# Adaptive-norm modulation matmul: split-precision path replaced by plain fp32 over four PSUM column groups

A Trainium2 kernel in raw Bass, reviewed for correctness before it was run.

## The reference

~~~python
import math
import jax, jax.numpy as jnp
from jax import lax
import numpy as np
D_MODEL = 1024
BATCH = 1
SEQ = 512
DEPTH = 1
DEC_BATCH = 8
DEC_SEQ = 1
PAST_LEN = 2048
PAGE_SIZE = 128
HEAD_DIM = 64
N_HEADS = 8
N_KV_HEADS = 2
GROUP = N_HEADS // N_KV_HEADS
ATTN_WIDTH = N_HEADS * HEAD_DIM
KV_WIDTH = N_KV_HEADS * HEAD_DIM
POOL_WIDTH = D_MODEL - ATTN_WIDTH
POOL_WINDOWS = (2, 4, 8, 16)
POOL_GROUP = POOL_WIDTH // len(POOL_WINDOWS)
POOL_BUF = max(POOL_WINDOWS) - 1
IN_WIDTH = ATTN_WIDTH + 2 * KV_WIDTH + POOL_WIDTH
WINDOW = 128
ATTN_BLOCK = 128
N_BUCKETS = 32
MAX_EXACT = 16
REL_MAX_DIST = 128
N_EXPERTS = 32
TOP_K = 4
D_FF = D_MODEL
SWIGLU_LIMIT = 7.0
SWIGLU_ALPHA = 1.702
MOE_BLOCK = 128
EPS = 1e-6
NEG_INF = -1e30
kernel_name = "hybrid_swa_pool_moe_adaln_step"
def rms_norm(x, g):
    xf = x.astype(jnp.float32)
    y = xf * lax.rsqrt(jnp.mean(xf * xf, axis=-1, keepdims=True) + EPS)
    return (y * g.astype(jnp.float32)).astype(x.dtype)
def modulate(x, shift, scale):
    return x * (1 + scale[:, None, :]) + shift[:, None, :]
def modulation(c, w_ada, b_ada):
    return jnp.split(jax.nn.silu(c) @ w_ada + b_ada, 6, axis=-1)
def t5_bucket(rel):
    n = jnp.maximum(rel, 0)
    nf = jnp.maximum(n, 1).astype(jnp.float32)
    large = MAX_EXACT + (jnp.log(nf / MAX_EXACT) / math.log(REL_MAX_DIST / MAX_EXACT)
                         * (N_BUCKETS - MAX_EXACT)).astype(jnp.int32)
    large = jnp.minimum(large, N_BUCKETS - 1)
    return jnp.where(n < MAX_EXACT, n, large)
def attend(q, k, v, rel, valid, sinks, rel_table):
    s = jnp.einsum('...qkgd,...skd->...kgqs', q, k).astype(jnp.float32) * (HEAD_DIM ** -0.5)
    bias = rel_table[t5_bucket(rel)].astype(jnp.float32)
    bias = bias.reshape(rel.shape + (N_KV_HEADS, GROUP)).transpose(2, 3, 0, 1)
    s = jnp.where(valid[..., None, None, :, :], s + bias, NEG_INF)
    sink = jnp.broadcast_to(sinks.astype(jnp.float32).reshape(N_KV_HEADS, GROUP, 1, 1),
                            s.shape[:-1] + (1,))
    p = jax.nn.softmax(jnp.concatenate([s, sink], axis=-1), axis=-1)[..., :-1]
    return jnp.einsum('...kgqs,...skd->...qkgd', p.astype(v.dtype), v)
def swa_prompt(q, k, v, sinks, rel_table):
    B, S = q.shape[:2]
    nblk = S // ATTN_BLOCK
    qb = q.reshape(B, nblk, ATTN_BLOCK, N_KV_HEADS, GROUP, HEAD_DIM)
    kb = k.reshape(B, nblk, ATTN_BLOCK, N_KV_HEADS, HEAD_DIM)
    vb = v.reshape(B, nblk, ATTN_BLOCK, N_KV_HEADS, HEAD_DIM)
    def band(t):
        prev = jnp.concatenate([jnp.zeros_like(t[:, :1]), t[:, :-1]], axis=1)
        return jnp.concatenate([prev, t], axis=2)
    qi = jnp.arange(ATTN_BLOCK, dtype=jnp.int32)[:, None]
    si = jnp.arange(2 * ATTN_BLOCK, dtype=jnp.int32)[None, :]
    rel = qi + ATTN_BLOCK - si
    kpos = (jnp.arange(nblk, dtype=jnp.int32)[:, None] - 1) * ATTN_BLOCK + si
    valid = ((rel >= 0) & (rel < WINDOW))[None] & (kpos >= 0)[:, None, :]
    out = attend(qb, band(kb), band(vb), rel, valid, sinks, rel_table)
    return out.reshape(B, S, ATTN_WIDTH)
def swa_sample(q, k_new, v_new, cache_k, cache_v, sinks, rel_table):
    Bd, T = q.shape[:2]
    W = cache_k.shape[1]
    kk = jnp.concatenate([cache_k, k_new], axis=1)
    vv = jnp.concatenate([cache_v, v_new], axis=1)
    rel = jnp.arange(T, dtype=jnp.int32)[:, None] + W - jnp.arange(W + T, dtype=jnp.int32)[None, :]
    valid = (rel >= 0) & (rel < WINDOW)
    out = attend(q, kk, vv, rel, valid, sinks, rel_table)
    return out.reshape(Bd, T, ATTN_WIDTH), kk[:, -W:], vv[:, -W:]
def pool_mixer(ext, pos0, w_pool, pool_scale):
    B, L, C = ext.shape
    T = L - POOL_BUF
    e32 = ext.astype(jnp.float32)
    cs = jnp.concatenate([jnp.zeros((B, 1, C), jnp.float32), jnp.cumsum(e32, axis=1)], axis=1)
    hi = cs[:, POOL_BUF + 1:]
    u = e32[:, POOL_BUF:]
    pos = pos0 + jnp.arange(T, dtype=jnp.int32)
    outs = []
    for g, w in enumerate(POOL_WINDOWS):
        sl = slice(g * POOL_GROUP, (g + 1) * POOL_GROUP)
        lo = cs[:, POOL_BUF + 1 - w: POOL_BUF + 1 - w + T, sl]
        cnt = jnp.minimum(pos + 1, w).astype(jnp.float32)[None, :, None]
        d = (hi[..., sl] - lo) / cnt - u[..., sl]
        outs.append(d.astype(ext.dtype) @ w_pool[g])
    return jnp.concatenate(outs, axis=-1) * pool_scale
def moe_ffn(h, w_router, b_router, w1, b1, w2, b2):
    N, D = h.shape
    logits = (h @ w_router + b_router).astype(jnp.float32)
    topv, topi = lax.top_k(logits, TOP_K)
    gates = jax.nn.softmax(topv, axis=-1)
    NK = N * TOP_K
    flat_e = topi.reshape(NK)
    flat_g = gates.reshape(NK)
    flat_t = jnp.repeat(jnp.arange(N, dtype=jnp.int32), TOP_K)
    order = jnp.argsort(flat_e)
    se, st, sg = flat_e[order], flat_t[order], flat_g[order]
    counts = jnp.bincount(flat_e, length=N_EXPERTS)
    starts = jnp.cumsum(counts) - counts
    padded = (counts + MOE_BLOCK - 1) // MOE_BLOCK * MOE_BLOCK
    pad_end = jnp.cumsum(padded)
    pad_start = pad_end - padded
    dest = pad_start[se] + (jnp.arange(NK, dtype=jnp.int32) - starts[se])
    n_blocks = -(-NK // MOE_BLOCK) + N_EXPERTS
    P = n_blocks * MOE_BLOCK
    buf_t = jnp.zeros((P,), jnp.int32).at[dest].set(st)
    buf_g = jnp.zeros((P,), jnp.float32).at[dest].set(sg)
    block_e = jnp.minimum(jnp.searchsorted(pad_end, jnp.arange(n_blocks, dtype=jnp.int32) * MOE_BLOCK,
                                           side='right'), N_EXPERTS - 1)
    def run_block(args):
        tok, e = args
        xb = h[tok]
        gu = xb @ w1[e] + b1[e]
        gate, up = gu[:, :D_FF], gu[:, D_FF:]
        gate = jnp.minimum(gate, SWIGLU_LIMIT)
        up = jnp.clip(up, -SWIGLU_LIMIT, SWIGLU_LIMIT)
        act = (up + 1) * (gate * jax.nn.sigmoid(SWIGLU_ALPHA * gate))
        return act @ w2[e] + b2[e]
    out = lax.map(run_block, (buf_t.reshape(n_blocks, MOE_BLOCK), block_e)).reshape(P, D)
    out = out * buf_g[:, None].astype(out.dtype)
    return jnp.zeros_like(h).at[buf_t].add(out)
def mixer_inputs(x, shift, scale, norm_mix, w_in, q_norm, k_norm):
    B, T, _ = x.shape
    h = modulate(rms_norm(x, norm_mix), shift, scale)
    z = h @ w_in
    q, k, v, u = jnp.split(z, [ATTN_WIDTH, ATTN_WIDTH + KV_WIDTH, ATTN_WIDTH + 2 * KV_WIDTH], axis=-1)
    q = rms_norm(q.reshape(B, T, N_KV_HEADS, GROUP, HEAD_DIM), q_norm)
    k = rms_norm(k.reshape(B, T, N_KV_HEADS, HEAD_DIM), k_norm)
    v = v.reshape(B, T, N_KV_HEADS, HEAD_DIM)
    return q, k, v, u
def block_output(x, attn, pool, gate_mix, shift_ffn, scale_ffn, gate_ffn, w_out, norm_ffn,
                 w_router, b_router, w1, b1, w2, b2):
    x = x + gate_mix[:, None, :] * (jnp.concatenate([attn, pool], axis=-1) @ w_out)
    h = modulate(rms_norm(x, norm_ffn), shift_ffn, scale_ffn)
    B, T, D = h.shape
    y = moe_ffn(h.reshape(B * T, D), w_router, b_router, w1, b1, w2, b2).reshape(B, T, D)
    return x + gate_ffn[:, None, :] * y
def setup_inputs(seed: int = 0) -> dict:
    key = jax.random.key(seed)
    ks = jax.random.split(key, 26)
    def nrm(k, shape, scale):
        return jax.random.normal(k, shape, jnp.float32) * scale
    W_BUF = min(WINDOW, PAST_LEN)
    D = D_MODEL
    return {
        'x_prompt': nrm(ks[0], (BATCH, SEQ, D), 1.0),
        'x_sample': nrm(ks[1], (DEC_BATCH, DEC_SEQ, D), 1.0),
        'cache_k': nrm(ks[2], (DEPTH, DEC_BATCH, W_BUF, N_KV_HEADS, HEAD_DIM), 1.0),
        'cache_v': nrm(ks[3], (DEPTH, DEC_BATCH, W_BUF, N_KV_HEADS, HEAD_DIM), 1.0),
        'state_pool': nrm(ks[4], (DEPTH, DEC_BATCH, POOL_BUF, POOL_WIDTH), 1.0),
        'c_prompt': nrm(ks[5], (BATCH, D), 1.0),
        'c_sample': nrm(ks[6], (DEC_BATCH, D), 1.0),
        'rel_bias': nrm(ks[7], (N_BUCKETS, N_HEADS), 0.5),
        'norm_mix': 1.0 + nrm(ks[8], (DEPTH, D), 0.1),
        'w_ada': nrm(ks[9], (DEPTH, D, 6 * D), D ** -0.5),
        'b_ada': nrm(ks[10], (DEPTH, 6 * D), 0.02),
        'w_in': nrm(ks[11], (DEPTH, D, IN_WIDTH), D ** -0.5),
        'q_norm': 1.0 + nrm(ks[12], (DEPTH, HEAD_DIM), 0.1),
        'k_norm': 1.0 + nrm(ks[13], (DEPTH, HEAD_DIM), 0.1),
        'sinks': nrm(ks[14], (DEPTH, N_HEADS), 1.0),
        'w_pool': nrm(ks[15], (DEPTH, len(POOL_WINDOWS), POOL_GROUP, POOL_GROUP), POOL_GROUP ** -0.5),
        'pool_scale': 0.5 + nrm(ks[16], (DEPTH, POOL_WIDTH), 0.1),
        'w_out': nrm(ks[17], (DEPTH, D, D), D ** -0.5),
        'norm_ffn': 1.0 + nrm(ks[18], (DEPTH, D), 0.1),
        'w_router': nrm(ks[19], (DEPTH, D, N_EXPERTS), D ** -0.5),
        'b_router': nrm(ks[20], (DEPTH, N_EXPERTS), 0.01),
        'w1': nrm(ks[21], (DEPTH, N_EXPERTS, D, 2 * D_FF), D ** -0.5),
        'b1': nrm(ks[22], (DEPTH, N_EXPERTS, 2 * D_FF), 0.01),
        'w2': nrm(ks[23], (DEPTH, N_EXPERTS, D_FF, D), D_FF ** -0.5),
        'b2': nrm(ks[24], (DEPTH, N_EXPERTS, D), 0.01),
    }
def reference(x_prompt, x_sample, cache_k, cache_v, state_pool, c_prompt, c_sample, rel_bias,
              norm_mix, w_ada, b_ada, w_in, q_norm, k_norm, sinks, w_pool, pool_scale, w_out,
              norm_ffn, w_router, b_router, w1, b1, w2, b2):
    xp, xs = x_prompt, x_sample
    S = xp.shape[1]
    w_keep_p = min(WINDOW, S)
    nkp, nvp, npp, nks, nvs, nps = [], [], [], [], [], []
    for l in range(DEPTH):
        sh_m, sc_m, g_m, sh_f, sc_f, g_f = modulation(c_prompt, w_ada[l], b_ada[l])
        q, k, v, u = mixer_inputs(xp, sh_m, sc_m, norm_mix[l], w_in[l], q_norm[l], k_norm[l])
        attn = swa_prompt(q, k, v, sinks[l], rel_bias)
        ext = jnp.concatenate([jnp.zeros((u.shape[0], POOL_BUF, POOL_WIDTH), u.dtype), u], axis=1)
        pool = pool_mixer(ext, 0, w_pool[l], pool_scale[l])
        nkp.append(k[:, -w_keep_p:])
        nvp.append(v[:, -w_keep_p:])
        npp.append(ext[:, -POOL_BUF:])
        xp = block_output(xp, attn, pool, g_m, sh_f, sc_f, g_f, w_out[l], norm_ffn[l],
                          w_router[l], b_router[l], w1[l], b1[l], w2[l], b2[l])
        sh_m, sc_m, g_m, sh_f, sc_f, g_f = modulation(c_sample, w_ada[l], b_ada[l])
        q, k, v, u = mixer_inputs(xs, sh_m, sc_m, norm_mix[l], w_in[l], q_norm[l], k_norm[l])
        attn, k_win, v_win = swa_sample(q, k, v, cache_k[l], cache_v[l], sinks[l], rel_bias)
        ext = jnp.concatenate([state_pool[l], u], axis=1)
        pool = pool_mixer(ext, PAST_LEN, w_pool[l], pool_scale[l])
        nks.append(k_win)
        nvs.append(v_win)
        nps.append(ext[:, -POOL_BUF:])
        xs = block_output(xs, attn, pool, g_m, sh_f, sc_f, g_f, w_out[l], norm_ffn[l],
                          w_router[l], b_router[l], w1[l], b1[l], w2[l], b2[l])
    return (xp, xs, jnp.stack(nkp), jnp.stack(nvp), jnp.stack(npp),
            jnp.stack(nks), jnp.stack(nvs), jnp.stack(nps))
_drawn_inputs = setup_inputs
def setup_inputs(seed=0):
    import zlib
    import numpy as np
    out = dict(_drawn_inputs(seed))
    spreads = {}
    factors = {'b1': 8.0, 'b2': 8.0}
    for name, (base, spread) in spreads.items():
        noise = np.random.default_rng([zlib.crc32(name.encode()), seed]).standard_normal(out[name].shape)
        drawn = base * np.exp(spread * noise) if base else spread * noise
        out[name] = __import__('jax').numpy.asarray(drawn.astype(out[name].dtype))
    for name, factor in factors.items():
        out[name] = (out[name] * factor).astype(out[name].dtype)
    return out
~~~

## The kernel before

This version passed the check below.

Parts that the change does not touch are left out, as marked.

~~~python
from contextlib import ExitStack
import numpy as np
import concourse.bass as bass
from concourse import mybir
from concourse.alu_op_type import AluOpType as ALU
ACT = mybir.ActivationFunctionType
AX_X = mybir.AxisListType.X
F32, F32R, BF16, I32, U32 = (mybir.dt.float32, mybir.dt.float32r, mybir.dt.bfloat16, mybir.dt.int32,
                             mybir.dt.uint32)
P = 128
D = 1024
SEQ, NS = 512, 8
TOK = SEQ + NS
HD, NH, NKV, GROUP = 64, 8, 2, 4
AW, KVW, PW = 512, 128, 512
IN_W = AW + 2 * KVW + PW
WINDOWS = (2, 4, 8, 16)
BUF = 15
NE, TOPK, DFF = 32, 4, 1024
LIMIT, ALPHA, EPS, NEG = 7.0, 1.702, 1e-6, -1e30
TP = SEQ // P
TT = TP + 1
ROWS = [P] * TP + [NS]
KC = D // P
SL = P
NOVER = (TOK * TOPK) // (SL + 1)
NPASS = NE + NOVER
NCOL = NPASS + 2
assert NOVER % 4 == 0
BLOCKS = -(-TOK // SL)
TCOL = BLOCKS * NE + 1
OOB = 1 << 20
LINE = 3 * P - 1
UNITS, W1_UNITS = 12, 8
HL = 4
ADA_SLOTS = 3
# ... lines 37 to 42 left out
def build(nc, i, o):
    m = Record()
    m.i, m.o = i, o
    with ExitStack() as ctx:
        def sem(name):
            return ctx.enter_context(nc.semaphore(name))
        m.sem = sem
        def dram(name, shape, dt):
            return nc.dram_tensor(name, shape, dt).ap()
# ... lines 52 to 60 left out
        m.bank = [ctx.enter_context(nc.psum_tensor(f"bank{b}", [P, 512], F32)) for b in range(8)]
# ... lines 62 to 91 left out
        kept_end = kept[0]
        raw0 = (kept_end + 63) // 64 * 64
        SLOT = 2048 * 4
        m.raw = at("raw", [P, UNITS, 2048], F32, raw0)
        wproj0 = raw0 + 7 * SLOT
        m.w_in = at("w_in_sb", [P, KC, IN_W], F32, wproj0)
        m.w_out = at("w_out_sb", [P, KC, D], F32, wproj0)
        m.Kc = at("Kc", [P, NS, P], F32, raw0 + 6 * SLOT)
        m.relrep = at("relrep", [NE + 1, NH, P], F32, raw0 + 6 * SLOT)
        m.Vc = at("Vc", [P, NS, P], F32, raw0 + 6 * SLOT + 4096)
        H0 = raw0 + UNITS * SLOT
        s3 = raw0 + 3 * SLOT
        m.w_pool = at("w_pool_sb", [P, 4, P], F32, s3)
        m.sp = at("sp", [NS * BUF, PW], F32, s3 + 2048)
        m.spT = at("spT", [P, 4, NS, BUF], F32, s3 + 4096)
        m.oh_line = at("oh_line_sb", [NE + 1, 3 * P], F32, s3 + 6144)
        m.vrow = at("vrow", [12, P], F32, s3 + 7680)
        m.line = at("line", [P, NH, LINE], F32, raw0 + 4 * SLOT)
        m.wlo = at("wlo", [P, ADA_SLOTS, 2048], F32R, raw0)
        m.whi = at("whi", [P, 2, 2048], F32R, s3 + 2048)
        m.bada = at("bada", [9, D], F32, raw0 + 4 * SLOT + 12288)
        m.crow = at("crow", [9, D], F32, raw0 + 4 * SLOT + 12288)
        m.xs = at("xs", [P, TT, D], F32, H0)
        m.hT = at("hT", [P, KC, TOK], F32, H0 + 20480)
        m.mixT = at("mixT", [P, KC, TOK], F32, H0 + 20480)
        m.zero = at("zero", [P, D], F32, H0 + 37120)
        m.qT = at("qT", [P, 4, TOK], F32, H0 + 37120)
        m.kT = at("kT", [P, NKV, TOK], F32, H0 + 45440)
        m.vt = at("vt", [P, TT, KVW], F32, H0 + 49600)
        m.U = at("U", [P, 4, BUF + SEQ], F32, H0 + 52160)
        m.Us = at("Us", [P, 4, NS], F32, H0 + 60608)
        m.xn = at("xn", [P, 2, D], F32, H0 + 60736)
# ... lines 124 to 132 left out
        m.sT = at("sT", [P, 64], F32, H0 + 77120)
        m.P64 = at("P64", [64, P], F32, H0 + 77376)
        m.PTs = at("PTs", [P, 64], F32, H0 + 77888)
        m.attn = at("attn", [P, NH * HD], F32, H0 + 81216)
        m.sq = at("sq", [P, 640], F32, H0 + 83264)
        m.qn = at("qn", [P, 512], F32, H0 + 85824)
        m.kd = at("kd", [P, NKV, 2, HD], F32, H0 + 87872)
        m.la = at("la", [P, BUF + SEQ], F32, H0 + 83264)
        m.lb = at("lb", [P, BUF + SEQ], F32, H0 + 85376)
        m.dT = at("dT", [P, SEQ], F32, H0 + 87488)
        m.s2_s = at("s2_s", [NS, D], F32, H0 + 83264)
        m.bb_hi = at("bb_hi", [NE, 3 * D], F32R, H0 + 89600)
        m.c2 = at("c2", [P, KC, P], F32R, H0 + 89600)
        m.gm_bc = at("gm_bc", [P, D], F32, H0 + 89600)
        m.g2_bc = at("g2_bc", [P, D], F32, H0 + 93696)
        m.s2_bc = at("s2_bc", [P, D], F32, H0 + 97792)
        m.nf = at("nf", [9, D], F32, H0 + 97792)
        m.mrow = at("mrow", [9, 2, 512], F32, H0 + 101888)
        m.ulast = at("ulast", [BUF, PW], F32, H0 + 101888)
        m.uslast = at("uslast", [NS, PW], F32, H0 + 81216)
        m.w_router = at("w_router_sb", [P, KC, NE], F32, H0 + 87488)
        m.oh_s = at("oh_s_sb", [NE + 1, P + 1], F32, H0 + 105984)
        m.relb = at("relb", [NE + 1, NH], F32, H0 + 106528)
        m.rel64 = at("rel64", [NE + 1, NS, NH], F32, H0 + 106560)
        m.kn = at("kn", [P, 2, KVW], F32, H0 + 105984)
        m.h2T = at("h2T", [P, KC, P], F32, H0 + 37120)
        m.junk = at("junk", [P, D], F32, H0 + 41216)
        r_at = [H0 + 45440]
# ... lines 161 to 197 left out
        m.aTh = at("aTh", [P, KC, P], F32R, H0 + 77824)
        m.aTl = at("aTl", [P, KC, P], F32R, H0 + 81920)
        m.gate = at("gate", [P, 512], F32, H0 + 86016)
        m.up = at("up", [P, 512], F32, H0 + 88064)
# ... lines 202 to 205 left out
        m.idx_g = at("idx_g", [P, 1], I32, H0 + 107040)
        m.yf = at("yf", [P, TT, D], F32, raw0)
        m.gf = at("gf", [P, 2, D], F32, raw0 + 40960)
        assert H0 + 107072 <= nc.sbuf_usable_end
        m.h2d = dram("h2d", [TOK, D], F32)
# ... lines 211 to 221 left out
def head(nc, m):
    i, o, bank, sem = m.i, m.o, m.bank, m.sem
    sems = []
    def signal(name):
        sems.append(nc.alloc_semaphore(name=name))
        return sems[-1]
    s = Record()
    s.bada_in = signal("bada_in")
    s.nf_in = signal("nf_in")
    s.mt_tr = signal("mt_tr")
    s.modT_ready = signal("modT_ready")
    s.us_rows = signal("us_rows")
    s.us_tr = signal("us_tr")
    s.gate_in = signal("gate_in")
    s.pay_ready = signal("pay_ready")
    s.ada_hi = signal("ada_hi")
    s.ada_lo = signal("ada_lo")
    s.c2_ready = signal("c2_ready")
    s.vecs_in = signal("vecs_in")
    s.c_in = signal("c_in")
    s.small_in = signal("small_in")
    s.bb_in = signal("bb_in")
    s.win_in = signal("win_in")
    s.wout_in = signal("wout_in")
    s.kv_in = signal("kv_in")
    s.newkv_in = signal("newkv_in")
    s.ident_ready = signal("ident_ready")
    s.zeros_ready = signal("zeros_ready")
    s.zero_out = signal("zero_out")
    s.vecs_tr = signal("vecs_tr")
# ... lines 252 to 261 left out
    s.xT_dve = signal("xT_dve")
    s.ada_used = signal("ada_used")
    s.g1_ready = signal("g1_ready")
    s.hT_half = signal("hT_half")
# ... lines 266 to 268 left out
    s.line_ready = signal("line_ready")
    s.skew_out = signal("skew_out")
    s.bias_in = signal("bias_in")
    s.bias64_tr = signal("bias64_tr")
    s.bias64_ready = signal("bias64_ready")
    s.bb_hi_done = signal("bb_hi_done")
    s.bb_lo_done = signal("bb_lo_done")
    s.bb_out = signal("bb_out")
    s.z_ready = signal("z_ready")
    s.sq_ready = signal("sq_ready")
# ... lines 279 to 367 left out
    ADA = 24
    CHUNKS = ADA // 2
    WHOLE = 8
# ... lines 371 to 373 left out
    def load_unit(sp, e, u):
# ... lines 375 to 381 left out
        else:
            f = 2 * (u - W1_UNITS)
            src = w2[ds(e), f * P:(f + 2) * P, :].rearrange("e (k p) n -> p (e k) n", k=2)
            sp.dma_start(m.raw[:, u, :].rearrange("p (k n) -> p k n", k=2), src).then_inc(m.raw_in[u], 16)
    m.load_unit = load_unit
    with nc.Block() as block:
        @block.sync
        def _(sp):
# ... lines 390 to 394 left out
            def load_ada(n):
                c, half = n // 2, n % 2
                if n >= ADA_SLOTS:
                    sp.wait_ge(s.ada_used, n - ADA_SLOTS + 1)
                src = i["w_ada"][0, half * 512:(half + 1) * 512, c * 512:(c + 1) * 512]
                sp.dma_start(m.raw[:, n % ADA_SLOTS, :].rearrange("p (k n) -> p k n", k=4),
                             src.rearrange("(k p) n -> p k n", p=P)).then_inc(ada_in[n % ADA_SLOTS], 16)
            def load_bada(q):
                sp.dma_start(m.bada[:], i["b_ada"][0:1, q * D:(q + 1) * D].to_broadcast([9, D])
                             ).then_inc(s.bada_in, 16)
            def store_mod(c):
                k, half = (c - 4) // 2, c % 2
                sp.wait_ge(s.mr_ready, c + 1)
                if c > 4:
                    sp.wait_ge(s.mod_out, 16 * (c - 4))
                sp.dma_start(m.modd[k, :, half * 512:half * 512 + 512], m.mrow[:, c % 2, :]).then_inc(s.mod_out, 16)
            for n in range(ADA_SLOTS):
                load_ada(n)
# ... lines 413 to 417 left out
            for n in range(ADA_SLOTS, ADA):
# ... lines 419 to 432 left out
                if n >= 14 and n % 2 == 0:
                    store_mod(n // 2 - 3)
            sp.wait_ge(s.bb_out, 32)
            sp.wait_ge(s.mod_out, 32)
            def load_bc(k, dst):
                sp.dma_start(dst[:], m.modd[k, NS:NS + 1, :].to_broadcast([P, D])).then_inc(s.bc_in, 16)
            sp.wait_ge(s.ada_used, ADA)
            load_bc(0, m.gm_bc)
            store_mod(9)
# ... lines 442 to 448 left out
            sp.wait_ge(s.pms_ready, 1)
            sp.wait_ge(s.dTs_ready, 4)
            sp.wait_ge(s.bias64_tr, 1)
            load_unit(sp, 0, 3)
            sp.wait_ge(s.skew_out, 16)
            sp.wait_ge(s.mr_ready, CHUNKS)
            load_unit(sp, 0, 4)
# ... lines 456 to 476 left out
        def _(gp):
# ... lines 478 to 514 left out
            gp.wait_ge(s.line_ready, NH)
            gp.dma_start(m.skew.rearrange("h (p n) -> p h n", n=LINE), m.line[:]).then_inc(s.skew_out, 16)
            gp.dma_start(m.Kc[:], ck.rearrange("b j g d -> j b (g d)")).then_inc(s.kv_in, 16)
            gp.dma_start(m.Vc[:], cv.rearrange("b j g d -> j b (g d)")).then_inc(s.kv_in, 16)
            gp.wait_ge(s.skew_out, 16)
            gp.wait_ge(s.x_tr, 2 * TT)
            for h in range(NH):
                src = m.skew[h, P - 1:P - 1 + P * (LINE - 1)].rearrange("(p n) -> p n", n=LINE - 1)
                gp.dma_start(m.bias[:, h, :], src[:, 0:2 * P]).then_inc(s.bias_in, 16)
            gp.wait_ge(s.bb_lo_done, 1)
            gp.dma_start(m.bd[:, 0, :], m.bb_hi[:]).then_inc(s.bb_out, 16)
            gp.dma_start(m.bd[:, 1, :], m.bb_lo[:]).then_inc(s.bb_out, 16)
            gp.wait_ge(s.bb_out, 32)
            gp.dma_start(m.nf[:], i["norm_ffn"].to_broadcast([9, D])).then_inc(s.nf_in, 16)
            gp.wait_ge(s.kv_in, 32)
# ... lines 530 to 542 left out
            for g, w in enumerate(WINDOWS):
# ... lines 544 to 565 left out
                if g:
                    gp.wait_ge(s.pm_ready, g)
                gp.tensor_tensor(m.dT[:], src[:, BUF:], m.U[:, g, BUF:], ALU.subtract).then_inc(s.pooled, 1)
            gp.wait_ge(s.pooled, 4)
            gp.wait_ge(s.ur_tr, 1)
# ... lines 571 to 618 left out
            gp.wait_ge(s.zero_out, TT * 16)
            gp.wait_ge(s.bb_out, 32)
        @block.scalar
        def _(act):
# ... lines 623 to 626 left out
            def norm_x(t):
                R = ROWS[t]
# ... lines 629 to 642 left out
            def take_x(t):
                act.wait_ge(s.x_tr, 2 * t + 1)
                R = ROWS[t]
# ... lines 646 to 652 left out
            act.wait_ge(s.bb_in, 32)
            nc.scalar.copy(m.bb_hi[:], m.bb[:]).then_inc(s.bb_hi_done, 1)
            def take_qT(t):
                act.wait_ge(s.qk_tr, t + 1)
                if not t:
                    act.wait_ge(s.zero_out, TT * 16)
                nc.scalar.copy(m.qT[:, :, tok(t)],
                               bank[0][:].rearrange("p (k n) -> p k n", k=4)[:, :, 0:ROWS[t]]).then_inc(s.qT_ready, 1)
            for t in range(TT):
# ... lines 662 to 666 left out
                nc.scalar.activation(m.sq[0:R, 512:640], zk[0:R, 0:KVW], ACT.Square).then_inc(s.sq_ready, 1)
                nc.scalar.copy(m.vt[0:R, t, :], zk[0:R, KVW:2 * KVW]).then_inc(s.vt_ready, 1)
                act.wait_ge(s.hss_ready, t + 1)
                if t:
# ... lines 671 to 676 left out
            for g in range(4):
                act.wait_ge(s.u_ready, g + 1)
                if not g:
                    act.wait_ge(s.pad_ready, 3)
                nc.scalar.copy(m.U[:, g, BUF:], bank[4 + g][:]).then_inc(s.U_ready, 1)
            def exps(t):
                act.wait_ge(s.sm_ready, t + 1)
                if t:
                    act.wait_ge(s.o_ready, t)
                c0 = 0 if t else P
                for h in range(NH):
                    e = nc.scalar.activation(m.Pb[:, h, c0:], m.Pb[:, h, c0:], ACT.Exp, bias=m.negm[:, h:h + 1],
                                             accum_out=m.den[:, h:h + 1])
                    if h % 2:
                        e.then_inc(s.p_ready, 1)
                nc.scalar.activation(m.esink[:], m.esink[:], ACT.Exp).then_inc(s.e_ready, 1)
            def split_ada(n):
                if n < ADA:
                    act.wait_ge(ada_in[n % ADA_SLOTS], 16 * (n // ADA_SLOTS + 1))
                    if n < WHOLE + 2:
                        act.wait_ge(s.dTs_ready, 4)
                        act.wait_ge(s.skew_out, 16)
                    else:
                        act.wait_ge(s.ada_used, n - 1)
                    nc.scalar.copy(m.whi[:, n % 2, :], m.raw[:, n % ADA_SLOTS, :]).then_inc(s.ada_hi, 1)
            def take_PT(t, pairs):
                for j in pairs:
                    act.wait_ge(s.pt_tr, 4 * t + j + 1)
                    if 4 * t + j >= 2:
                        act.wait_ge(s.pv_done, 4 * t + j - 1)
                    if t:
                        nc.scalar.copy(m.PT[:, j % 2, :], bank[j % 2][:]).then_inc(s.pt_ev, 1)
                    else:
                        nc.scalar.copy(m.PT[:, j % 2, :].rearrange("p (a b n) -> p a b n", a=2, b=2)[:, :, 1, :],
                                       bank[j % 2][:].rearrange("p (a b n) -> p a b n", a=2, b=2)[:, :, 1, :]
                                       ).then_inc(s.pt_ev, 1)
            def take_attn(t):
                act.wait_ge(s.at_tr, t + 1)
                nc.scalar.copy(m.mixT[:, 0:4, tok(t)],
                               bank[3][:].rearrange("p (k n) -> p k n", k=4)).then_inc(s.at_ev, 1)
            split_ada(WHOLE)
            for t in range(TP):
                n = WHOLE + 4 * t
                exps(t)
                split_ada(n + 1)
                if t:
                    take_attn(t - 1)
                take_PT(t, (0, 1))
                split_ada(n + 2)
                take_PT(t, (2, 3))
                act.wait_ge(s.pm_ready, t + 1)
                nc.scalar.activation(m.mixT[:, 4 + t, 0:SEQ], bank[2][:], ACT.Copy,
                                     scale=m.vecsT[:, 8 + t:9 + t]).then_inc(s.pm_done, 1)
                split_ada(n + 3)
                split_ada(n + 4)
            take_attn(TP - 1)
            act.wait_ge(s.pms_ready, 1)
            for g in range(4):
                nc.scalar.activation(m.mixT[:, 4 + g, SEQ:TOK], bank[2][:, g * NS:(g + 1) * NS], ACT.Copy,
                                     scale=m.vecsT[:, 8 + g:9 + g]).then_inc(s.pms_done, 1)
            def squares(t):
                R = ROWS[t]
                act.wait_ge(s.x1_ready, t + 1)
                if t:
                    act.wait_ge(s.ss2_ready, t)
                nc.scalar.activation(m.junk[0:R, :], m.xs[0:R, t, :], ACT.Square,
                                     accum_out=m.ss2[0:R, t:t + 1]).then_inc(s.ss2_ready, 1)
# ... lines 744 to 746 left out
            def take_h2T(t):
                for half in range(2):
                    act.wait_ge(s.h2_tr, 2 * t + half + 1)
                    if t and not half:
                        act.wait_ge(s.rt_ready, t)
                    nc.scalar.copy(m.h2T[:, 4 * half:4 * half + 4, 0:ROWS[t]],
                                   bank[half][:].rearrange("p (k n) -> p k n", k=4)[:, :, 0:ROWS[t]]
                                   ).then_inc(s.h2T_ready, 1)
# ... lines 755 to 776 left out
        def _(v):
# ... lines 778 to 785 left out
            v.wait_ge(s.c_tr, 1)
            v.tensor_copy(m.cT[:].rearrange("p k n -> p (k n)"), bank[6][:, 0:72]).then_inc(s.cT_ready, 1)
            def mod_row(c):
                v.wait_ge(s.ada_used, 2 * c + 2)
                v.wait_ge(s.bada_in, 16 * (c // 2 + 1))
                if c >= 2:
                    if c < 6:
                        v.wait_ge(s.mt_tr, c - 1)
                    else:
                        v.wait_ge(s.mod_out, 16 * (c - 5))
                added = v.tensor_tensor(m.mrow[:, c % 2, :], ada_bank[c][0:9, :], m.bada[:, c % 2 * 512:c % 2 * 512 + 512],
                                        ALU.add)
                if c >= WHOLE // 2:
                    step(added)
                    added = v.tensor_tensor(m.mrow[:, c % 2, :], m.mrow[:, c % 2, :], ada_bank[c][32:41, :], ALU.add)
                if c in (8, 9):
                    step(added)
                    v.wait_ge(s.nf_in, 16)
                    added = v.scalar_tensor_tensor(m.mrow[:, c % 2, :], m.mrow[:, c % 2, :], 1.0,
                                                   m.nf[:, c % 2 * 512:c % 2 * 512 + 512], ALU.add, ALU.mult)
                added.then_inc(s.mr_ready, 1)
            for t in range(TT):
                R = ROWS[t]
                v.wait_ge(s.rms_ready, t + 1)
                v.reciprocal(m.rstd[0:R, t:t + 1], m.rstd[0:R, t:t + 1]).then_inc(s.rstd_ready, 1)
                if t:
                    v.wait_ge(s.x_tr, 2 * t)
# ... lines 813 to 849 left out
            v.wait_ge(s.bb_hi_done, 1)
            v.tensor_tensor(m.bb_lo[:], m.bb[:], m.bb_hi[:].bitcast(F32), ALU.subtract).then_inc(s.bb_lo_done, 1)
            def take_kT(t):
                v.wait_ge(s.qk_tr, t + 1)
# ... lines 854 to 891 left out
            v.tensor_copy(m.spT[:].rearrange("p g b t -> p g (b t)"),
                          bank[0][:, 0:480].rearrange("p (g n) -> p g n", g=4)).then_inc(s.spT_ready, 1)
            v.wait_ge(s.spT_ready, 1)
            for g, w in enumerate(WINDOWS):
                v.tensor_reduce(m.dTs[:, g, :], m.spT[:, g, :, BUF + 1 - w:], AX_X, ALU.add).then_inc(s.spool_step, 1)
            v.wait_ge(s.spool_step, 4)
            v.wait_ge(s.Us_ready, 1)
            v.tensor_tensor(m.dTs[:], m.dTs[:], m.Us[:], ALU.add).then_inc(s.spool_step, 1)
            v.wait_ge(s.spool_step, 5)
            for g, w in enumerate(WINDOWS):
                v.scalar_tensor_tensor(m.dTs[:, g, :], m.dTs[:, g, :], 1.0 / w, m.Us[:, g, :], ALU.mult,
                                       ALU.subtract).then_inc(s.dTs_ready, 1)
            v.wait_ge(s.bb_out, 32)
            step(v.memset(m.c2[:].bitcast(F32), 0.0))
            step(v.tensor_copy(m.c2[:, :, 0:9], m.cT[:]))
            v.tensor_tensor(m.c2[:, :, 32:41], m.cT[:], m.c2[:, :, 0:9].bitcast(F32), ALU.subtract).then_inc(s.c2_ready, 1)
            def low_ada(n):
                if n < ADA:
                    v.wait_ge(s.ada_hi, n - WHOLE + 1)
                    v.tensor_tensor(m.wlo[:, n % ADA_SLOTS, :], m.raw[:, n % ADA_SLOTS, :],
                                    m.whi[:, n % 2, :].bitcast(F32), ALU.subtract).then_inc(s.ada_lo, 1)
            def scores(t, banks):
                c0 = 0 if t else P
                if not t and 0 in banks:
                    v.wait_ge(s.bias_in, NH * 16)
                for j in banks:
                    v.wait_ge(s.sc_ready, 4 * t + j + 1)
                    g, odd = j // 2, j % 2
                    heads = slice(4 * g + odd, 4 * g + odd + 3, 2)
                    if t:
                        v.wait_ge(s.pt_tr, 4 * (t - 1) + 2 * g + 2)
                    v.scalar_tensor_tensor(m.Pb[:, heads, c0:],
                                           bank[4 + j][:].rearrange("p (a n) -> p a n", a=2)[:, :, c0:],
                                           HD ** -0.5, m.bias[:, heads, c0:], ALU.mult,
                                           ALU.add).then_inc(s.sc_used, 1)
            def maxima(t):
                c0 = 0 if t else P
                v.wait_ge(s.sc_used, 4 * t + 4)
                step(v.tensor_reduce(m.m8[:], m.Pb[:, :, c0:], AX_X, ALU.max))
                step(v.tensor_tensor(m.m8[:], m.m8[:], m.sinks_bc[:], ALU.max))
                v.tensor_scalar(m.negm[:], m.m8[:], -1.0, None, ALU.mult)
                v.tensor_tensor(m.esink[:], m.sinks_bc[:], m.m8[:], ALU.subtract).then_inc(s.sm_ready, 1)
            def sums(t):
                v.wait_ge(s.e_ready, t + 1)
# ... lines 936 to 938 left out
                v.reciprocal(m.rden[:], m.den[:]).then_inc(s.o_ready, 1)
            def normed(t):
                v.wait_ge(s.o_ready, t + 1)
                v.wait_ge(s.pv_done, 4 * t + 4)
                if t:
                    v.wait_ge(s.at_tr, t)
                else:
                    v.wait_ge(s.new_out, 8 * 16)
                    v.wait_ge(s.us_tr, 1)
                v.tensor_tensor(m.attn[:].rearrange("p (h d) -> p h d", d=HD),
                                bank[3][:].rearrange("p (h d) -> p h d", d=HD),
                                m.rden[:].unsqueeze(2).to_broadcast([P, NH, HD]), ALU.mult).then_inc(s.attn_ready, 1)
            low_ada(WHOLE)
            scores(0, range(4))
            maxima(0)
            for t in range(TP):
                n = WHOLE + 4 * t
                low_ada(n + 1)
                if t + 1 < TP:
                    scores(t + 1, (0, 1))
                low_ada(n + 2)
                mod_row(2 * t + 4)
                if t + 1 < TP:
                    scores(t + 1, (2, 3))
                sums(t)
                if t + 1 < TP:
                    maxima(t + 1)
                low_ada(n + 3)
                normed(t)
                low_ada(n + 4)
                mod_row(2 * t + 5)
            for half in range(2):
                v.wait_ge(s.kc_tr, half + 1)
                v.tensor_copy(m.KcT[:, 4 * half:4 * half + 4, :].rearrange("p k n -> p (k n)"),
                              bank[4 + half][:]).then_inc(s.kcT_ready, 1)
            v.wait_ge(s.qT_ready, TT)
            for g in range(NKV):
                for q in range(GROUP):
                    src = 64 * (q % 2)
                    v.tensor_copy(m.qsT[64 * g:64 * g + 64, g, :, q],
                                  m.qT[src:src + 64, 2 * g + q // 2, SEQ:TOK]).then_inc(s.qs_ready, 1)
            v.wait_ge(s.s_sc, 1)
# ... lines 981 to 987 left out
            def sample_softmax():
# ... lines 989 to 997 left out
                v.tensor_scalar(m.s64[:, 1:2], m.s64[:, 0:1], -1.0, None, ALU.mult).then_inc(s.s_step, 1)
                v.tensor_tensor(m.s64[:, 3:4], m.bias64[:, P:P + 1], m.s64[:, 0:1], ALU.subtract).then_inc(s.s_step, 1)
                v.wait_ge(s.s_exp, 2)
                v.tensor_tensor(m.s64[:, 2:3], m.s64[:, 2:3], m.s64[:, 3:4], ALU.add).then_inc(s.s_soft, 1)
# ... lines 1002 to 1014 left out
            def route(t):
                R = ROWS[t]
# ... lines 1017 to 1023 left out
                v.tensor_tensor(m.gates[0:R, t, :], m.v8[0:R, t, 0:TOPK], m.v8[0:R, t, 0:1].to_broadcast([R, TOPK]),
                                ALU.subtract).then_inc(s.gate_in, 1)
                step(v.tensor_tensor(m.ohk[0:R, t], m.iota_e[0:R, :].unsqueeze(1).to_broadcast([R, TOPK, NE]),
                                     m.idx[0:R, t, :].unsqueeze(2).to_broadcast([R, TOPK, NE]), ALU.is_equal))
# ... lines 1028 to 1030 left out
            def place(t):
                R = ROWS[t]
# ... lines 1033 to 1047 left out
            def mixed(t):
                R = ROWS[t]
                gm, g2, s2 = (m.gm_bc, m.g2_bc, m.s2_bc) if t < TP else (m.gm_s, m.g2_s, m.s2_s)
                v.wait_ge(s.xo_ready, t + 1)
                if t in (0, TP):
                    v.wait_ge(s.bc_in if not t else s.bcs_in, 3 * 16)
                if t >= 2:
                    v.wait_ge(s.h2_tr, 2 * (t - 1))
# ... lines 1056 to 1089 left out
            step(v.tensor_tensor_scan(m.ends[:], m.nov[:], m.zero_e[:], 0.0, ALU.add, ALU.add))
            step(v.tensor_tensor(m.starts[:], m.ends[:], m.nov[:], ALU.subtract))
            over = m.iota_o[:].unsqueeze(2).to_broadcast([1, NOVER + 1, NE])
            step(v.tensor_tensor(m.behind[:], over, m.ends[:].unsqueeze(1).to_broadcast([1, NOVER + 1, NE]), ALU.is_ge))
            step(v.tensor_reduce(m.ovf[:, 0], m.behind[:], AX_X, ALU.add))
            v.tensor_scalar(m.eid[:, NE + 1:NE + 1 + NOVER + 1], m.ovf[:, 0], float(NE - 1), None, ALU.min)
            step(v.tensor_tensor(m.begun[:], over, m.starts[:].unsqueeze(1).to_broadcast([1, NOVER + 1, NE]), ALU.is_ge))
            step(v.tensor_tensor(m.begun[:], m.begun[:], m.behind[:], ALU.subtract))
            step(v.tensor_reduce(m.ovf[:, 1], m.begun[:], AX_X, ALU.add))
            step(v.scalar_tensor_tensor(m.starts[:], m.starts[:], -float(NE), m.iota_e[0:1, :], ALU.mult, ALU.add))
# ... lines 1100 to 1107 left out
        def _(pe):
            mm, tr = nc.tensor.matmul, nc.tensor.transpose
            pe.wait_ge(s.ident_ready, 1)
            pe.wait_ge(s.vecs_in, 2 * 16)
            tr(bank[7][:, 0:12], m.vrow[:], m.ident[0:12, 0:12]).then_inc(s.vecs_tr, 1)
            pe.wait_ge(s.c_act, 1)
            for k in range(KC):
                last = tr(bank[6][:, 9 * k:9 * k + 9], m.crow[:, k * P:(k + 1) * P], m.ident[0:9, 0:9])
            last.then_inc(s.c_tr, 1)
            pe.wait_ge(s.cT_ready, 1)
            def ada(n):
                c, half = n // 2, n % 2
                if n < WHOLE:
                    pe.wait_ge(ada_in[n % ADA_SLOTS], 16 * (n // ADA_SLOTS + 1))
                else:
                    pe.wait_ge(s.c2_ready, 1)
                    pe.wait_ge(s.ada_lo, n - WHOLE + 1)
                    if half == 0 and c % 2:
                        pe.wait_ge(s.pm_done, (c - WHOLE // 2) // 2 + 1)
                if not half and c >= 2:
                    pe.wait_ge(s.mr_ready, c - 1 if c < 4 else c)
                for k in range(4):
                    first, final = half == 0 and k == 0, half == 1 and k == 3
                    if n >= WHOLE:
                        cs = m.c2[:, 4 * half + k, :]
                        mm(bank[2][:], cs, m.whi[:, n % 2, k * 512:(k + 1) * 512], start=first, stop=False)
                        last = mm(bank[2][:], cs, m.wlo[:, n % ADA_SLOTS, k * 512:(k + 1) * 512],
                                  start=False, stop=final)
                        continue
                    last = mm(ada_bank[c][0:9, :], m.cT[:, 4 * half + k, :], m.raw[:, n % ADA_SLOTS, k * 512:(k + 1) * 512],
                              start=first, stop=final)
                last.then_inc(s.ada_used, 1)
            def turn_x(t):
                R = ROWS[t]
                pe.wait_ge(s.xn_ready, t + 1)
                for half in range(2):
                    if t:
                        pe.wait_ge((s.xT_act, s.xT_dve)[half], t)
                    for k in range(4):
                        c = 4 * half + k
                        last = tr(bank[half][:, k * P:k * P + R], m.xn[0:R, t % 2, c * P:(c + 1) * P],
                                  m.ident[0:R, 0:R])
                    last.then_inc(s.x_tr, 1)
            def turn_mod(c):
                pe.wait_ge(s.mr_ready, c + 1)
                for b in range(4):
                    last = tr(bank[7][:, (4 * c + b) * 9:(4 * c + b + 1) * 9], m.mrow[:, c % 2, b * P:(b + 1) * P],
                              m.ident[0:9, 0:9])
                last.then_inc(s.mt_tr, 1)
# ... lines 1157 to 1165 left out
            for h in range(NH):
                if h >= 2:
                    pe.wait_ge(s.line_ready, h - 1)
                mm(bank[4 + h % 2][:, 0:LINE], m.relrep[:, h, :], m.oh_line[:, 0:LINE], start=True,
                   stop=True).then_inc(s.line_tr, 1)
            mm(bank[6][0:64, 0:P + 1], m.rel64[:].rearrange("p b h -> p (b h)"), m.oh_s[:], start=True,
               stop=True).then_inc(s.bias64_tr, 1)
            turn_mod(2)
# ... lines 1174 to 1176 left out
            def turn_qk(t):
                R = ROWS[t]
# ... lines 1179 to 1193 left out
            for t in range(TT):
# ... lines 1195 to 1197 left out
                if t == TP:
                    pe.wait_ge(s.h_ready, KC + 1)
                if t >= 2:
                    pe.wait_ge(s.qk_ready, t - 1)
# ... lines 1202 to 1281 left out
            for t in range(TP):
# ... lines 1283 to 1295 left out
                pe.wait_ge(s.mr_ready, 2 * t + 5)
                mm(bank[2][:], m.w_pool[:, t, :], m.dT[:], start=True, stop=True).then_inc(s.pm_ready, 1)
                values(t, 2)
                ada(4 * t + 10)
# ... lines 1300 to 1311 left out
            last.then_inc(s.ur_tr, 1)
            pe.wait_ge(s.dTs_ready, 4)
            pe.wait_ge(s.mr_ready, CHUNKS)
            for g in range(4):
# ... lines 1316 to 1325 left out
            pe.wait_ge(s.wout_in, 64)
            pe.wait_ge(s.pm_done, 4)
            pe.wait_ge(s.pms_done, 4)
            def sample_values():
# ... lines 1330 to 1348 left out
            def turn_h2(t):
                R = ROWS[t]
# ... lines 1351 to 1360 left out
            def router(t):
                R = ROWS[t]
# ... lines 1363 to 1411 left out
def experts(nc, m):
# ... lines 1413 to 1429 left out
    def tok(t):
        return slice(t * P, t * P + ROWS[t])
    def passes(eng, body, first=0):
        with eng.Fori(first, NE) as p:
            body(p, p)
# ... lines 1435 to 1441 left out
    with nc.Block() as block:
# ... lines 1443 to 1458 left out
        def _(gp):
# ... lines 1460 to 1465 left out
            gp.indirect_dma_start(m.xg[:], None, m.h2d, bass.IndirectOffsetOnAxis(ap=m.idx_g[:], axis=0),
                                  bounds_check=limit, oob_is_err=False).then_inc(xg_in, 16)
            gp.dma_start(m.bhl[:], m.bd[0]).then_inc(bhl_in, 16)
            def store(p):
# ... lines 1470 to 1475 left out
            def one(p, e):
# ... lines 1477 to 1486 left out
                gp.indirect_dma_start(m.xg[:], None, m.h2d, bass.IndirectOffsetOnAxis(ap=m.idx_g[:], axis=0),
                                      bounds_check=limit, oob_is_err=False).then_inc(xg_in, 16)
                store(p)
                gp.wait_ge(b2_used, p + 1)
# ... lines 1491 to 1501 left out
        def _(act):
            def high(p, u):
                act.wait_ge(m.raw_in[u], (p + 1) * (32 if u < W1_UNITS else 16))
                act.wait_ge(unit_used, p * UNITS + (u + 1))
                nc.scalar.copy(m.hi[:, u % HL, :], m.raw[:, u, :]).then_inc(hi_done, 1)
            def high_x(p, half):
                act.wait_ge(tx_tr, p * 2 + (half + 1))
# ... lines 1509 to 1520 left out
            def high_a(p, j):
                act.wait_ge(ta_tr, p * 2 + (j + 2))
                nc.scalar.activation(m.aTh[:, 4 * j:4 * j + 4, :].rearrange("p k n -> p (k n)"), bank_a[:], ACT.Copy,
                                     scale=1.0 / ALPHA).then_inc(ah_done, 1)
            def one(p, e, first=False):
                for u in range(3):
                    high(p, u)
# ... lines 1528 to 1551 left out
        def _(v):
            def low(p, u):
                v.wait_ge(hi_done, p * UNITS + (u + 1))
                v.tensor_tensor(m.lo[:, u % HL, :], m.raw[:, u, :], m.hi[:, u % HL, :].bitcast(F32),
                                ALU.subtract).then_inc(lo_done, 1)
            def low_x(p, half):
                v.wait_ge(xh_done, p * 2 + (half + 1))
                ks = slice(4 * half, 4 * half + 4)
                v.tensor_tensor(m.xTl[:, ks, :].rearrange("p k n -> p (k n)"), bank_x[:],
                                m.xTh[:, ks, :].bitcast(F32).rearrange("p k n -> p (k n)"),
                                ALU.subtract).then_inc(xl_done, 1)
            def limit(p, j):
                gate, upb = gate_up[j]
# ... lines 1565 to 1573 left out
            def low_a(p, j):
                v.wait_ge(ah_done, p * 2 + (j + 1))
                ks = slice(4 * j, 4 * j + 4)
                v.scalar_tensor_tensor(m.aTl[:, ks, :].rearrange("p k n -> p (k n)"), bank_a[:], 1.0 / ALPHA,
                                       m.aTh[:, ks, :].bitcast(F32).rearrange("p k n -> p (k n)"), ALU.mult,
                                       ALU.subtract).then_inc(al_done, 1)
            def one(p, e, first=False):
                for u in range(7):
                    low(p, u)
# ... lines 1583 to 1604 left out
            for t in range(TT):
                R = ROWS[t]
# ... lines 1607 to 1609 left out
        def _(pe):
# ... lines 1611 to 1640 left out
            def down_half(p, u, kk):
                k = 2 * (u - W1_UNITS) + kk
                if not kk:
                    pe.wait_ge(lo_done, p * UNITS + (u + 1))
                    pe.wait_ge(al_done, p * 2 + (2 if u < 10 else 3))
                return products(outb, m.aTh[:, k, :], m.aTl[:, k, :], u % HL, kk * D, k == KC - 1)
            def bias(banks, c0, c1):
# ... lines 1648 to 1687 left out
OUTS = [("y_prompt", (1, SEQ, D)), ("y_sample", (NS, 1, D)), ("new_k_prompt", (1, 1, P, NKV, HD)),
# ... lines 1689 to 1708 left out
def kernel(**inputs):
# ... lines 1710 to 1713 left out
    for name, a in {**inputs, **constants()}.items():
        a = np.ascontiguousarray(a)
        arrays[f"in_{name}"] = a
        ins[name] = nc.dram_tensor(f"in_{name}", a.shape, mybir.dt.from_np(a.dtype), kind="ExternalInput").ap()
    for name, shape in OUTS:
        outs[name] = nc.dram_tensor(f"out_{name}", shape, F32, kind="ExternalOutput").ap()
# ... lines 1720 to 1723 left out
~~~

## The change

The modulation projection `silu(c) @ w_ada` previously ran its later chunks as an F32R high/low split, with ScalarE and VectorE preparing `whi`, `wlo` and `c2`. This version runs every chunk as a plain fp32 matmul straight from the loaded weights. The four 128-row slices of each half go to PSUM partitions 0, 32, 64 and 96, so that the nine-column matmuls can share the array. VectorE then adds the four partial rows to the bias, and the split buffers, their semaphores and their work inside the attention loop go away.

~~~diff
--- before.py
+++ after.py
@@ -106,10 +106,8 @@
         m.spT = at("spT", [P, 4, NS, BUF], F32, s3 + 4096)
         m.oh_line = at("oh_line_sb", [NE + 1, 3 * P], F32, s3 + 6144)
         m.vrow = at("vrow", [12, P], F32, s3 + 7680)
         m.line = at("line", [P, NH, LINE], F32, raw0 + 4 * SLOT)
-        m.wlo = at("wlo", [P, ADA_SLOTS, 2048], F32R, raw0)
-        m.whi = at("whi", [P, 2, 2048], F32R, s3 + 2048)
         m.bada = at("bada", [9, D], F32, raw0 + 4 * SLOT + 12288)
         m.crow = at("crow", [9, D], F32, raw0 + 4 * SLOT + 12288)
         m.xs = at("xs", [P, TT, D], F32, H0)
         m.hT = at("hT", [P, KC, TOK], F32, H0 + 20480)
@@ -141,9 +139,8 @@
         m.lb = at("lb", [P, BUF + SEQ], F32, H0 + 85376)
         m.dT = at("dT", [P, SEQ], F32, H0 + 87488)
         m.s2_s = at("s2_s", [NS, D], F32, H0 + 83264)
         m.bb_hi = at("bb_hi", [NE, 3 * D], F32R, H0 + 89600)
-        m.c2 = at("c2", [P, KC, P], F32R, H0 + 89600)
         m.gm_bc = at("gm_bc", [P, D], F32, H0 + 89600)
         m.g2_bc = at("g2_bc", [P, D], F32, H0 + 93696)
         m.s2_bc = at("s2_bc", [P, D], F32, H0 + 97792)
         m.nf = at("nf", [9, D], F32, H0 + 97792)
@@ -233,11 +230,8 @@
     s.us_rows = signal("us_rows")
     s.us_tr = signal("us_tr")
     s.gate_in = signal("gate_in")
     s.pay_ready = signal("pay_ready")
-    s.ada_hi = signal("ada_hi")
-    s.ada_lo = signal("ada_lo")
-    s.c2_ready = signal("c2_ready")
     s.vecs_in = signal("vecs_in")
     s.c_in = signal("c_in")
     s.small_in = signal("small_in")
     s.bb_in = signal("bb_in")
@@ -689,17 +683,8 @@
                                              accum_out=m.den[:, h:h + 1])
                     if h % 2:
                         e.then_inc(s.p_ready, 1)
                 nc.scalar.activation(m.esink[:], m.esink[:], ACT.Exp).then_inc(s.e_ready, 1)
-            def split_ada(n):
-                if n < ADA:
-                    act.wait_ge(ada_in[n % ADA_SLOTS], 16 * (n // ADA_SLOTS + 1))
-                    if n < WHOLE + 2:
-                        act.wait_ge(s.dTs_ready, 4)
-                        act.wait_ge(s.skew_out, 16)
-                    else:
-                        act.wait_ge(s.ada_used, n - 1)
-                    nc.scalar.copy(m.whi[:, n % 2, :], m.raw[:, n % ADA_SLOTS, :]).then_inc(s.ada_hi, 1)
             def take_PT(t, pairs):
                 for j in pairs:
                     act.wait_ge(s.pt_tr, 4 * t + j + 1)
                     if 4 * t + j >= 2:
@@ -713,23 +698,17 @@
             def take_attn(t):
                 act.wait_ge(s.at_tr, t + 1)
                 nc.scalar.copy(m.mixT[:, 0:4, tok(t)],
                                bank[3][:].rearrange("p (k n) -> p k n", k=4)).then_inc(s.at_ev, 1)
-            split_ada(WHOLE)
             for t in range(TP):
-                n = WHOLE + 4 * t
                 exps(t)
-                split_ada(n + 1)
                 if t:
                     take_attn(t - 1)
                 take_PT(t, (0, 1))
-                split_ada(n + 2)
                 take_PT(t, (2, 3))
                 act.wait_ge(s.pm_ready, t + 1)
                 nc.scalar.activation(m.mixT[:, 4 + t, 0:SEQ], bank[2][:], ACT.Copy,
                                      scale=m.vecsT[:, 8 + t:9 + t]).then_inc(s.pm_done, 1)
-                split_ada(n + 3)
-                split_ada(n + 4)
             take_attn(TP - 1)
             act.wait_ge(s.pms_ready, 1)
             for g in range(4):
                 nc.scalar.activation(m.mixT[:, 4 + g, SEQ:TOK], bank[2][:, g * NS:(g + 1) * NS], ACT.Copy,
@@ -794,11 +773,12 @@
                     else:
                         v.wait_ge(s.mod_out, 16 * (c - 5))
                 added = v.tensor_tensor(m.mrow[:, c % 2, :], ada_bank[c][0:9, :], m.bada[:, c % 2 * 512:c % 2 * 512 + 512],
                                         ALU.add)
-                if c >= WHOLE // 2:
+                for q in range(1, 4):
                     step(added)
-                    added = v.tensor_tensor(m.mrow[:, c % 2, :], m.mrow[:, c % 2, :], ada_bank[c][32:41, :], ALU.add)
+                    added = v.tensor_tensor(m.mrow[:, c % 2, :], m.mrow[:, c % 2, :], ada_bank[c][32 * q:32 * q + 9, :],
+                                            ALU.add)
                 if c in (8, 9):
                     step(added)
                     v.wait_ge(s.nf_in, 16)
                     added = v.scalar_tensor_tensor(m.mrow[:, c % 2, :], m.mrow[:, c % 2, :], 1.0,
@@ -900,17 +880,8 @@
             v.wait_ge(s.spool_step, 5)
             for g, w in enumerate(WINDOWS):
                 v.scalar_tensor_tensor(m.dTs[:, g, :], m.dTs[:, g, :], 1.0 / w, m.Us[:, g, :], ALU.mult,
                                        ALU.subtract).then_inc(s.dTs_ready, 1)
-            v.wait_ge(s.bb_out, 32)
-            step(v.memset(m.c2[:].bitcast(F32), 0.0))
-            step(v.tensor_copy(m.c2[:, :, 0:9], m.cT[:]))
-            v.tensor_tensor(m.c2[:, :, 32:41], m.cT[:], m.c2[:, :, 0:9].bitcast(F32), ALU.subtract).then_inc(s.c2_ready, 1)
-            def low_ada(n):
-                if n < ADA:
-                    v.wait_ge(s.ada_hi, n - WHOLE + 1)
-                    v.tensor_tensor(m.wlo[:, n % ADA_SLOTS, :], m.raw[:, n % ADA_SLOTS, :],
-                                    m.whi[:, n % 2, :].bitcast(F32), ALU.subtract).then_inc(s.ada_lo, 1)
             def scores(t, banks):
                 c0 = 0 if t else P
                 if not t and 0 in banks:
                     v.wait_ge(s.bias_in, NH * 16)
@@ -947,26 +918,21 @@
                     v.wait_ge(s.us_tr, 1)
                 v.tensor_tensor(m.attn[:].rearrange("p (h d) -> p h d", d=HD),
                                 bank[3][:].rearrange("p (h d) -> p h d", d=HD),
                                 m.rden[:].unsqueeze(2).to_broadcast([P, NH, HD]), ALU.mult).then_inc(s.attn_ready, 1)
-            low_ada(WHOLE)
+            v.wait_ge(s.bb_out, 32)
             scores(0, range(4))
             maxima(0)
             for t in range(TP):
-                n = WHOLE + 4 * t
-                low_ada(n + 1)
                 if t + 1 < TP:
                     scores(t + 1, (0, 1))
-                low_ada(n + 2)
                 mod_row(2 * t + 4)
                 if t + 1 < TP:
                     scores(t + 1, (2, 3))
                 sums(t)
                 if t + 1 < TP:
                     maxima(t + 1)
-                low_ada(n + 3)
                 normed(t)
-                low_ada(n + 4)
                 mod_row(2 * t + 5)
             for half in range(2):
                 v.wait_ge(s.kc_tr, half + 1)
                 v.tensor_copy(m.KcT[:, 4 * half:4 * half + 4, :].rearrange("p k n -> p (k n)"),
@@ -1116,27 +1082,16 @@
             last.then_inc(s.c_tr, 1)
             pe.wait_ge(s.cT_ready, 1)
             def ada(n):
                 c, half = n // 2, n % 2
-                if n < WHOLE:
-                    pe.wait_ge(ada_in[n % ADA_SLOTS], 16 * (n // ADA_SLOTS + 1))
-                else:
-                    pe.wait_ge(s.c2_ready, 1)
-                    pe.wait_ge(s.ada_lo, n - WHOLE + 1)
-                    if half == 0 and c % 2:
-                        pe.wait_ge(s.pm_done, (c - WHOLE // 2) // 2 + 1)
+                pe.wait_ge(ada_in[n % ADA_SLOTS], 16 * (n // ADA_SLOTS + 1))
+                if n >= WHOLE and half == 0 and c % 2:
+                    pe.wait_ge(s.pm_done, (c - WHOLE // 2) // 2 + 1)
                 if not half and c >= 2:
                     pe.wait_ge(s.mr_ready, c - 1 if c < 4 else c)
                 for k in range(4):
-                    first, final = half == 0 and k == 0, half == 1 and k == 3
-                    if n >= WHOLE:
-                        cs = m.c2[:, 4 * half + k, :]
-                        mm(bank[2][:], cs, m.whi[:, n % 2, k * 512:(k + 1) * 512], start=first, stop=False)
-                        last = mm(bank[2][:], cs, m.wlo[:, n % ADA_SLOTS, k * 512:(k + 1) * 512],
-                                  start=False, stop=final)
-                        continue
-                    last = mm(ada_bank[c][0:9, :], m.cT[:, 4 * half + k, :], m.raw[:, n % ADA_SLOTS, k * 512:(k + 1) * 512],
-                              start=first, stop=final)
+                    last = mm(ada_bank[c][32 * k:32 * k + 9, :], m.cT[:, 4 * half + k, :],
+                              m.raw[:, n % ADA_SLOTS, k * 512:(k + 1) * 512], start=half == 0, stop=half == 1)
                 last.then_inc(s.ada_used, 1)
             def turn_x(t):
                 R = ROWS[t]
                 pe.wait_ge(s.xn_ready, t + 1)
~~~

## The check

The check is the build for the chip, then a run in the instruction-level simulator with its race detector on. The run must end, and the outputs must be finite and agree with the reference within bounds. The ways it can end:

A. it passes
B. a data race: two accesses to the same memory (SBUF, PSUM or DRAM) that nothing orders, a PSUM bank conflict among them
C. a semaphore race: a wait that different increments can meet, or an increment or clear that is not ordered with a wait and can change what the wait sees
D. deadlock or hang: instructions wait on each other for ever, whether the build finds the cycle, the simulator stops, or the run times out
E. NaN or inf turns up in an output or on the way
F. wrong values: finite, but they differ from the reference by more than the check allows
G. a read of memory that was never written or still holds another tile's data, or an access out of bounds
H. the build refuses the kernel: no space, an operand or instruction that the hardware rules do not allow, or a check of the builder such as low-precision accumulation
I. the chip stops the program with an error

## The review, before the run

**PSUM accumulation.** `start=half == 0, stop=half == 1` opens four groups in one bank and closes them in the next `ada` call. The outputs are `32 * k:32 * k + 9`, one quadrant each. The Trainium skill's PSUM page says a starting matmul clears written-bits over the bank times only the quadrants it writes. Slice k=1 therefore cannot clear k=0, and half 1 adds onto half 0 in each quadrant. The rows 0..8, 32..40, 64..72 and 96..104 that `mod_row` reads are all written for every c. The old path wrote `bank[2][:]` while VectorE read `ada_bank[c]`, so `ada_bank[c]` is bank 2 for c >= 4.

**Sum.** Eight K slices, two per quadrant, make K = 1024. The first add takes quadrant 0 plus `bada`; `for q in range(1, 4)` adds the rest. Each read-modify-write of `mrow` follows `step(added)`. Only the last instruction increments `mr_ready`, so the count stays one per row. Each add has one PSUM operand. `mrow` starts at partition 0 against PSUM at 32q, a form already used with 32.

**Weight slots.** PE now reads `m.raw[:, n % ADA_SLOTS]` directly after `ada_in >= 16 * (n // 3 + 1)`. The load of n+3 waits for `ada_used >= n + 1`, so no second increment of that slot's semaphore can be in flight. `ada_used` still rises once per n, to 24, on the last matmul. The TensorE page supports one increment on the last tile, because matmuls complete in program order.

**Bank 2 in the loop.**
- The pool matmul waits for `mr_ready >= 2t+5`, so row 2t+4 has been read.
- `ada(4t+10)` has odd c and waits for `pm_done >= t+1`.
- The next even c waits for `mr_ready >= c`.
- The sample pool waits for `CHUNKS`.

These hold without the deleted waits.

**Lost transitive order.**
- ScalarE no longer waits for `dTs_ready` and `skew_out`. `exps` waits for `sm_ready`, which VectorE raises after the dTs work and after `bias_in`, itself behind `skew_out`.
- VectorE keeps `bb_out >= 32` before `scores(0)`.
- The P transposes and the attention values on PE follow `p_ready`, hence VectorE's earlier work.
- The exposed place is `ada(8)`. It used to wait for `c2_ready` and `ada_lo`, so it came after every earlier VectorE and ScalarE read of bank 2. Now it has only `ada_in` and `mr_ready >= 4`. If bank 2 held projection or sample-u results, the order must come from `qk_ready`, or from the bank 4..7 handover before the score matmuls. Those lines are not shown. The z banks look covered by `qk_ready`; a sample-u copy in bank 2 would not be certain.

**Aliases.** `whi`, `wlo` and `c2` only vanish; no new overlap appears. The `load_unit(sp, 0, 3)` and `load_unit(sp, 0, 4)` waits still cover `w_pool`, `spT`, `oh_line`, `line` and `bada`. `gm_bc` follows `ada_used >= 24` and `bb_out`.

**Deadlock.** Waits are removed, and PE's new `ada_in` wait replaces one it already had through ScalarE and VectorE. `store_mod(4)` after load 14 needs row 4, which needs loads 8 and 9, already issued. No cycle forms.

**Build.** All operands are F32. The output starts at 0, 32, 64 and 96 with M = 9, inside one 32-column tile. The TensorE page lists 96 as a legal column start. No visible matmul in the earlier version starts its output at 96, and the call gives no explicit tile position, so a builder that derives it more narrowly would refuse. No shown code still uses `n`, `split_ada`, `low_ada` or the removed signals.

**Numerics.** fp32 throughout is at least as accurate as the split; only the summation order changes.

Least trust: the output at partition 96, then `ada(8)` on bank 2.

A 63%, B 12%, C 1%, D 3%, E 1%, F 4%, G 2%, H 13%, I 1%

Forecast: A.

## The result

The version passed the check. It also gave the right result on a Trainium2 chip.

## An earlier try

An earlier version of this change failed with a data race:

~~~text
RaceCondition: Single-core race (core 0)
WRITE(Pb_108) without proper synchronization with prior op READ(bb_lo_107) that updates bb_out to 32, but this WRITE only waited on bb_out >= 0. The prior op is SDMA packets on SWDGE queue 0 (qPoolDynamic) engines 0,1,2,3,4,5,6,7,8,9,10,11,12,13,14,15 (#35 on engine 0).
Prior Instruction I-391 :  PL DMACopy out=[dt.float32r@bd_set+3072:[[6144, 32], [1, 3072]]] in=[dt.float32r@bb_lo_107_set:[[3072, 32], [1, 3072]]] queue=qPoolDynamic mode=Copy oob_is_err=True cce_op=AluOpType.bypass single_packet=False ant_dge_precooked=False  update:S[bb_out]+=16
Current Instruction I-1084 : DVE TensorScalarPtr wait:S[sc_ready]>=1 out=[dt.float32@Pb_108_set+128:[[2048, 128], [512, 2], [1, 128]]] in=[dt.float32@bank4_set+128:[[512, 128], [256, 2], [1, 128]], 0.125, dt.float32@bias_103_set+128:[[2048, 128], [512, 2], [1, 128]]] op0=AluOpType.mult reverse0=False op1=AluOpType.add reverse1=False apply_transpose=False is_tensor_scalar_addr=False is_scalar_tensor_tensor=True is_tensor_tensor_scan=False negate_second_output=False  update:S[sc_used]++1
~~~

From that version to this one:

~~~diff
--- before.py
+++ after.py
@@ -913,18 +913,19 @@
                 v.wait_ge(s.pv_done, 4 * t + 4)
                 if t:
                     v.wait_ge(s.at_tr, t)
                 else:
                     v.wait_ge(s.new_out, 8 * 16)
                     v.wait_ge(s.us_tr, 1)
                 v.tensor_tensor(m.attn[:].rearrange("p (h d) -> p h d", d=HD),
                                 bank[3][:].rearrange("p (h d) -> p h d", d=HD),
                                 m.rden[:].unsqueeze(2).to_broadcast([P, NH, HD]), ALU.mult).then_inc(s.attn_ready, 1)
+            v.wait_ge(s.bb_out, 32)
             scores(0, range(4))
             maxima(0)
             for t in range(TP):
                 if t + 1 < TP:
                     scores(t + 1, (0, 1))
                 mod_row(2 * t + 4)
                 if t + 1 < TP:
                     scores(t + 1, (2, 3))
                 sums(t)
~~~

## Which parts matter

Each of these was run through the same check:

- the change without its part at lines 237 to 701 (from `s.ada_hi = signal("ada_hi")`) of the kernel before: passed the check

## Why

**The VectorE wait on `bb_out`.** The removed `c2` block began with `v.wait_ge(s.bb_out, 32)`. For `c2` that wait protected `bb_hi`, which sat at the same address, `H0 + 89600`. It also protected something else. GpSimd's `gp.dma_start(m.bd[:, 1, :], m.bb_lo[:])` reads `bb_lo`, and the tool reports the first write of `Pb` in `scores` as racing with that read.

The earlier try deleted the wait together with the block. It failed with a data race: the write "only waited on bb_out >= 0". The wait on `bias_in` could not stand in, because GpSimd issues the bias loads before the two `bb_out` stores. This version places `v.wait_ge(s.bb_out, 32)` directly before `scores(0, range(4))`, and the race is gone. That one line is the whole difference between the two versions.

The wait adds no cycle. VectorE raises `bb_lo_done` earlier in its own stream. The old wait stood at nearly the same point, with only the rest of the `c2` block and `low_ada(WHOLE)` executed between the two places.

**Four groups in one bank.** Outputs start at partitions 0, 32, 64 and 96, with nine rows each, so each slice has its own quadrant. The Trainium skill's PSUM page says a starting matmul clears the written-bits of the bank only in the quadrants it writes. With `start=half == 0`, each quadrant is cleared once and half 1 adds to it. Keeping the old rule, `half == 0 and k == 0`, would have left three quadrants uncleared, so they could add onto older sums (not run).

**The sum of the quadrants.** Each quadrant holds two of the eight K slices. `for q in range(1, 4)` now runs for every `c`, so all four quadrants are added. Keeping the condition `c >= WHOLE // 2` would have dropped three quarters of K for `c < 4` (not run). `step(added)` stands between dependent adds, and `mr_ready` still rises once per row.

**Weight slots.** PE reads `raw` directly. `ada(8)` waits for slot 2 at 16 * 3 = 48, the loads 2, 5 and 8. Load 11 reuses that slot only after `ada_used >= 9`, so `ada(8)` has finished. One increment per `ada` call keeps the total at 24.

**Bank 2 in the attention loop.** The pool matmul of trip t waits for `mr_ready >= 2t+5`, so row 2t+4 has been read. `ada(4t+10)` has c = 2t+5 and waits for `pm_done >= t+1`. The next even chunk, c = 2t+6, waits for `mr_ready >= 2t+6`. These waits do not depend on `ada_lo` or `c2_ready`.

**The inert part.** With the unused signals and the `split_ada` definition left in, the version also passed. That deletion is cleanup; the calls were removed elsewhere.

**Not settled.** `ada(8)` lost its waits on `c2_ready` and `ada_lo`; it now waits directly on `ada_in` and still on `mr_ready >= 4`. The detector found no race on bank 2 there, but the printed lines do not show which wait orders the earlier readers of that bank. No run isolated the start flags or the row sums.

## On a chip

The per-quadrant written-bits and the use of one bank by different column tiles are chip behaviour that a simulator can only model; the PSUM page describes both as the kernel needs them. This version also gave the right result on a Trainium2 chip, which agrees with that but is no proof about timing in every run.

## The review in hindsight

The forecast was right. The deciding step is "VectorE keeps `bb_out >= 32` before `scores(0)`": the earlier try shows that exactly this line separates a pass from a data race. The review listed it without saying that it guards the `bb_lo` read against the `Pb` write.

The quadrant argument and the bank 2 counts agree with the result. The largest doubt, the output at partition 96, was closed by the build, and the review had already noted that 96 is a legal column start.

One step went past the printed lines: "The P transposes and the attention values on PE follow `p_ready`" quotes no PE wait. The doubt about `ada(8)` on bank 2 was fair to state, and the run found no race there.

## What to carry to other kernels

When a block is deleted, follow each wait inside it past the block: it may also order a later instruction on the same engine against an aliased buffer. Keep or move the wait unless another one covers every later user; here its loss was a data race and putting it back was the whole repair. When one accumulation is spread over PSUM quadrants by matmuls that write one quadrant each, give each quadrant its own starting matmul and check that the reader sums all of them for every chunk.
